# A change to a kernel

A Trainium2 kernel in raw Bass. Each change is traced through the code before it is run; then its result is given, and at the end why.

## The inputs

From the reference program:

~~~python
D_MODEL = 1024
BATCH = 1
SEQ = 512
DEPTH = 2
HEAD_DIM = 64
N_HEADS = D_MODEL // HEAD_DIM
SB_HEADS = N_HEADS // 2
NSA_HEADS = N_HEADS - SB_HEADS
NSA_KV_GROUPS = 2
FOX_HEADS = N_HEADS
CMP_LEN = 32
CMP_STRIDE = 16
SEL_LEN = 64
SEL_TOP = 16
WINDOW = 512
N_BRANCH = 3
Q_BLOCK = 128
ROPE_THETA = 500000.0
ROT_DIM = HEAD_DIM // 4
D_FF = 256 * ((8 * D_MODEL // 3 + 255) // 256)
CONV_WIDTH = 3
NORM_EPS = 1e-6
N_EVEN = (DEPTH + 1) // 2
N_ODD = DEPTH // 2
SB_W = SB_HEADS * HEAD_DIM
NSA_QW = NSA_HEADS * HEAD_DIM
NSA_KVW = NSA_KV_GROUPS * HEAD_DIM
EVEN_SPLITS = (SB_W, SB_W, SB_W, NSA_QW) + (NSA_KVW,) * 6 + (NSA_HEADS * N_BRANCH,)
EVEN_IN = sum(EVEN_SPLITS)
FOX_W = FOX_HEADS * HEAD_DIM
ODD_SPLITS = (FOX_W, FOX_W, FOX_W, FOX_HEADS)
ODD_IN = sum(ODD_SPLITS)
N_ATT_HEADS = 8
ATT_W = N_ATT_HEADS * HEAD_DIM
N_IDX_HEADS = 4
IDX_DIM = HEAD_DIM
INDEX_TOPK_MAX = 256
D_SSM = D_MODEL
SSM_HEAD_DIM = 64
N_SSM_HEADS = D_SSM // SSM_HEAD_DIM
N_GROUPS = 2
def setup_inputs(seed=0):
    out = dict(first_inputs(seed))
    for name, value in second_inputs(seed + 1).items():
        if name != "x":
            out[name + "_2"] = value
    return out
def setup_inputs(seed=0):
    import zlib
    import numpy as np
    out = dict(_drawn_inputs(seed))
    spreads = {}
    factors = {'attn_norm': 3.016,
     'ev_cmp_pos_k': 8.0,
     'ffn_conv_b': 3.983,
     'final_norm': 2.742,
     'b_ada_2': 2.801,
     'norm_g_2': 3.016,
     'conv_b_2': 8.0,
     'd_skip_2': 3.855,
     'ssm_norm_g_2': 4.88}
    for name, (base, spread) in spreads.items():
        noise = np.random.default_rng([zlib.crc32(name.encode()), seed]).standard_normal(out[name].shape)
        drawn = base * np.exp(spread * noise) if base else spread * noise
        out[name] = jnp.asarray(drawn.astype(out[name].dtype))
    for name, factor in factors.items():
        out[name] = (out[name] * factor).astype(out[name].dtype)
    return out
~~~

## The kernel

This version passes the check below. Parts that the changes do not touch are left out, as marked.

~~~python
from collections.abc import Iterator
from contextlib import ExitStack
import numpy as np
import concourse.bass as bass
from concourse import mybir
F32 = mybir.dt.float32
F32R = mybir.dt.float32r
BF16 = mybir.dt.bfloat16
ALU = mybir.AluOpType
ACT = mybir.ActivationFunctionType
AX = mybir.AxisListType
P = 128
D = 1024
KD = D // P
SEQ = 512
NT = SEQ // P
DH = 64
SCALE = DH ** -0.5
# ... lines 19 to 24 left out
NCMP = 31
CMP_LEN = 32
CMP_STRIDE = 16
TOPK = 128
RAW = 5
# ... lines 30 to 35 stand in the diff
    first = 2 * n if n < 2 else n + 2
    return [(layer, j // KD, j % KD) for j in range(first, first + (2 if n < 2 else 1))]
def stream():
# ... lines 39 to 42 left out
    def proj(name, layer, start, width):
        for i in range(0, width, P):
            full(name, layer, list(range(start + i, start + min(i + P, width))))
    def tall(name, layer, kt, first=0):
# ... lines 47 to 105 left out
def vec_layout():
    at, n = {}, 0
# ... lines 108 to 116 left out
        at[name, layer] = n
# ... lines 118 to 126 left out
        table[name] = (n, w)
# ... lines 128 to 134 left out
def constants():
# ... lines 136 to 149 left out
    def rope(rot, theta, pos):
# ... lines 151 to 159 left out
        for base in (0, DH):
            for j in range(DH):
                if j < half:
                    src, s = j + half, -1.0
                elif j < rot:
                    src, s = j - half, 1.0
# ... lines 166 to 193 left out
    return f, b, rot
def finish(steps):
# ... lines 196 to 201 stand in the diff
            steps = [f(eng) if f else iter(()) for f in functions]
            for i in order:
                next(steps[i], None)
# ... lines 205 to 211 stand in the diff
    def __getitem__(self, at):
        p, part, k, f = at
        return self.parts[part][p, k, f]
class Signal:
    def __init__(self, sem, known, final=False):
        self.sem, self.known, self.count, self.at = sem, known or {}, 0, {}
        self.final = final
    def mark(self, key=None, n=1):
        self.count += n
        assert key is None or key not in self.at, key
        self.at[key] = self.count
        return self.sem, n
    def __getitem__(self, key):
        return self.sem, self.known.get(key, 1) if not self.final else self.known[key]
class Banks:
    def __init__(self, places, signals, known):
        self.places, self.signals, self.known = places, signals, known or {}
        self.at, self.drained, self.last, self.turn, self.panel_of = {}, {}, {}, {}, {}
        self.last_panel = self.known.get("panel_of")
    def take(self, pe, key, pool=ALL_BANKS):
        n = self.turn.get(pool, 0)
        self.turn[pool] = n + 1
        place = pool[n % len(pool)]
        if place in self.last:
            name, count = self.known["drained"][self.last[place]] if self.known else (next(iter(self.signals)), 1)
            pe.wait_ge(self.signals[name].sem, count)
        self.last[place] = key
        self.at[key] = place
        return self.places[place]
# ... lines 241 to 245 left out
def build(nc, ins, out, known=None, final=False):
# ... lines 247 to 254 left out
    with ExitStack() as ctx:
# ... lines 256 to 260 left out
        hT = sb("hT", [P, 2, KD, SEQ], F32R)
# ... lines 262 to 268 left out
        arena = sb("arena", [P, ARENA])
# ... lines 270 to 275 left out
        filled, act_made, dve_made, pool_made = (signals[n] for n in SIGNALS)
        places = dict(enumerate(psum))
        places[NBANK] = mean_bank
        banks = Banks(places, signals, known)
# ... lines 280 to 290 left out
        def col(name, layer, k=0, parts=P):
            o = VEC[name, layer] + k
            return vec[0:parts, o:o + 1]
        class Area:
            def __init__(self, base=0):
                self.at = base
            def take(self, *shape):
                n = int(np.prod(shape))
                a = arena[:, self.at:min(self.at + n, ARENA)]
                self.at += n
                assert self.at <= ARENA, self.at
                if len(shape) == 2:
                    a = a.rearrange("p (a b) -> p a b", a=shape[0])
                elif len(shape) == 3:
                    a = a.rearrange("p (a b c) -> p a b c", a=shape[0], b=shape[1])
                return a
            def take_r(self, *shape):
                at = self.at
                self.take(int(np.prod(shape)))
                a = arena_r[:, at:self.at]
                if len(shape) == 2:
                    return a.rearrange("p (a b) -> p a b", a=shape[0])
                return a.rearrange("p (a b c) -> p a b c", a=shape[0], b=shape[1])
            def take16(self, n):
                a = arena[:, self.at:self.at + n // 2].bitcast(BF16)
                self.at += n // 2
                return a
# ... lines 318 to 334 left out
        def landed(eng, panel):
            eng.wait_ge(panel_landed[panel % RAW], 16 * (panel // RAW + 1))
        def tile_of(pe):
# ... lines 338 to 341 left out
            if kinds[panel] == "split":
                if j == 0:
                    pe.wait_ge(*dve_made["w_lo", panel])
                slot = place[panel] % PARTS
                return (wparts[:, slot, 0, j, :], wparts[:, slot, 1, j, :]), ends
            if j == 0:
# ... lines 348 to 353 stand in the diff
                if ready:
                    pe.wait_ge(*ready(k))
                last = k == rows - 1
                mm(pe, bank[:, :], lhsT=hi, rhs=rhs[:, 0, k, :], start=(k == 0), stop=False)
# ... lines 358 to 363 stand in the diff
            bank = banks.take(pe, (key, "nat", n))
            for t in range(NT):
                tp(pe, bank[:, t * width:(t + 1) * width], src[0:width, t * P:(t + 1) * P], ident[0:width, 0:width],
                   done=(key, "nat", n) if t == NT - 1 else None)
        def turned_bank(key, n, width=P):
            return banks[key, "nat", n][:, 0:NT * width].rearrange("p (t w) -> p t w", t=NT)
        split_at = {"act": 0, "dve": 0}
        def keep_up(eng, who, key):
            if banks.last_panel is None:
                return
            end = banks.last_panel[key]
            upto = place[end] + PARTS - 1
            while split_at[who] <= min(upto, len(splits) - 1):
                i = split_at[who]
                p = splits[i]
                if any(k != "split" for k in kinds[end + 1:max(end, p - RAW) + 1]):
                    return
                split_at[who] += 1
                slot = i % PARTS
                if who == "act":
                    landed(eng, p)
                    if i >= PARTS:
                        eng.wait_ge(*filled["panel", splits[i - PARTS]])
                    eng.activation(wparts[:, slot, 0, :, :], ring[:, p % RAW, :, :], ACT.Copy)\
                       .then_inc(*act_made.mark(("w_hi", p)))
                else:
                    eng.wait_ge(*act_made["w_hi", p])
                    eng.tensor_tensor(wparts[:, slot, 1, :, :], ring[:, p % RAW, :, :],
                                      wparts[:, slot, 0, :, :].bitcast(F32), ALU.subtract)\
                       .then_inc(*dve_made.mark(("w_lo", p)))
        def act_bank(act, key):
            keep_up(act, "act", key)
            act.wait_ge(*filled[key])
# ... lines 397 to 399 left out
        def act_hi(act, dst, src, key):
            act.activation(dst, src, ACT.Copy).then_inc(*act_made.mark((key, "hi")))
        def dve_lo(dve, hi, lo, src, key):
            dve.wait_ge(*act_made[key, "hi"])
            dve.tensor_tensor(lo, src, hi.bitcast(F32), ALU.subtract).then_inc(*dve_made.mark((key, "lo")))
        def act_square(act, key, src, k, waits):
# ... lines 406 to 409 left out
            act.activation(hv[:, k % 4, :], src[:, k, :], ACT.Square).then_inc(*act_made.mark((key, "sq", k)))
# ... lines 411 to 414 left out
        def dve_inverse(dve, key, r, bank, last):
            dve.wait_ge(*filled[last])
            dve.tensor_scalar(r, bank, EPS, None, ALU.add).then_inc(*dve_made.mark((key, "eps")))
# ... lines 418 to 422 left out
        def norm(key, gain, free=None, mod=None, to_x=False):
            def act_part(act):
# ... lines 425 to 427 left out
                if free is not None:
                    act.wait_ge(*free)
# ... lines 430 to 438 left out
            def dve_part(dve):
                dve_inverse(dve, key, rstd[:, 0, :], mean_bank[:, :], (key, "m", KD - 1))
                dve.wait_ge(*act_made[key, "rstd"])
                if free is not None:
                    dve.wait_ge(*free)
                for k in range(KD + 1):
                    if k < KD:
                        g = col(*gain, k) if mod is None else mod[0](k)
                        if k >= 4 and not to_x:
                            dve.wait_ge(*dve_made[(key, k - 4), "lo"])
# ... lines 449 to 452 left out
                    if k and not to_x:
                        j = k - 1
                        hi, lo = hT[:, 0, j, :], hT[:, 1, j, :]
                        if mod is None:
                            dve_lo(dve, hi, lo, hv[:, j % 4, :], (key, j))
                        else:
                            dve.wait_ge(*act_made[(key, j), "hi"])
                            dve.scalar_tensor_tensor(out=lo, in0=hv[:, j % 4, :], scalar=mod[1](j),
                                                     in1=hi.bitcast(F32), op0=ALU.add, op1=ALU.subtract)\
                               .then_inc(*dve_made.mark(((key, j), "lo")))
            return act_part, pe_part, dve_part
        def h_at(key):
            return lambda k: dve_made[(key, k), "lo"]
        def softmax_maps(key, maps, Pb, PT, mx, sm, ready, two=ALL_BANKS, out=ALL_BANKS):
            M = len(maps)
            on_act = [i % 2 == 0 for i in range(M)]
            def pe_part(pe):
                for w in ready:
                    pe.wait_ge(*w)
# ... lines 472 to 477 stand in the diff
                        mm(pe, bank[:, 0:W], lhsT=m["q"], rhs=m["k"], start=True, stop=not extra,
# ... lines 479 to 484 left out
                    if 2 <= i < M + 2:
                        j = i - 2
                        m = maps[j]
                        n = m["width"] // P
                        pe.wait_ge(*act_made[key, "p", j])
                        bank = banks.take(pe, (key, "t", j), two)
                        for t in range(n):
                            tp(pe, bank[:, t * P:(t + 1) * P], Pb[:, j % 3, t * P:(t + 1) * P], ident,
                               done=(key, "t", j) if t == n - 1 else None)
                    if i >= 3:
                        j = i - 3
# ... lines 496 to 501 stand in the diff
                               stop=(t == n - 1), done=(key, "o", j) if t == n - 1 else None)
                    yield
            def act_part(act):
                for i in range(M + 3):
                    if i < M:
                        W = maps[i]["width"]
# ... lines 508 to 510 left out
                        act.activation(Pb[:, i % 3, 0:W], banks[key, "s", i][:, 0:W], ACT.Exp, bias=mx(i),
# ... lines 512 to 523 left out
            def dve_part(dve):
                for i in range(M + 3):
# ... lines 526 to 538 left out
                            dve.tensor_tensor(sm(j), sm(j), maps[j]["gate"], ALU.mult)\
# ... lines 540 to 549 left out
                    if i >= 3:
# ... lines 551 to 553 left out
                        dve.wait_ge(*dve_made[key, "gated" if m["gate"] is not None else "inv", j])
                        o = banks[key, "o", j][:, 0:DH]
                        if m["add"] is not None:
                            dve.wait_ge(*m["add"])
                            dve.scalar_tensor_tensor(out=m["out"], in0=o, scalar=sm(j), in1=m["out"], op0=ALU.mult,
                                                     op1=ALU.add).then_inc(*dve_made.mark((key, "out", j)))
# ... lines 560 to 565 left out
        def turned(key, src, dst, n, waits, free=()):
# ... lines 567 to 591 left out
        def turned_parts(key, src, dst, waits):
            def pe_part(pe):
                for w in waits:
                    pe.wait_ge(*w)
                for k in range(KD):
                    bank = banks.take(pe, (key, k))
                    for t in range(NT):
                        tp(pe, bank[:, t * P:(t + 1) * P], src[:, t, k * P:(k + 1) * P], ident,
# ... lines 600 to 606 left out
                    dve_lo(dve, dst[:, 0, k, :], dst[:, 1, k, :], banks[key, k][:, :], (key, k))
                    banks.drain((key, k), "dve_made")
# ... lines 609 to 615 stand in the diff
            def pe_after(pe, i):
                it = items[i]
                if it["kind"] == "rope":
                    rope_parts(it["key"], it["n"], it["dst"], table)[0](pe)
                elif it["kind"] == "turn":
# ... lines 621 to 630 stand in the diff
                    w = it.get("width", P)
                    act.wait_ge(*filled[it["key"], "nat", it["n"]])
                    act.activation(it["dst"], turned_bank(it["key"], it["n"], w), it["func"])\
                       .then_inc(*act_made.mark((it["key"], "turned", it["n"])))
                    banks.drain((it["key"], "nat", it["n"]), "act_made")
# ... lines 636 to 645 stand in the diff
                            j = turns.index(i)
# ... lines 647 to 660 stand in the diff
                if it["kind"] == "rope":
                    rope_parts(key, n, it["dst"], table)[1](dve, rtmp[:, ropes.index(i) % 2, :])
                elif it["kind"] == "turn" and "func" not in it:
                    dve.wait_ge(*filled[key, "nat", n])
                    dve.tensor_copy(it["dst"], turned_bank(key, n, it.get("width", P)))\
                       .then_inc(*dve_made.mark((key, "turned", n)))
                    banks.drain((key, "nat", n), "dve_made")
                elif it["kind"] == "own":
                    it["do"](dve)
# ... lines 670 to 678 stand in the diff
        def back_to_x(key, src, rows, ready, nxt, gate=None):
            def pe_part(pe):
                for n in range(KD):
                    pe_linear(pe, key, n, src, rows, ready if n == 0 else None)
# ... lines 683 to 692 left out
        def dve_residual(dve, key, gate=None):
# ... lines 694 to 705 left out
        def act_conv_start(act, key, n, cv, w, b, free):
            act_bank(act, (key, n))
            for f in free:
                act.wait_ge(*f)
            act.activation(cv, banks[key, n][:, :], ACT.Identity, bias=b, scale=w)\
               .then_inc(*act_made.mark((key, "tap", n)))
        def dve_conv_taps(dve, key, n, cv, ws):
            keep_up(dve, "dve", (key, n))
            dve.wait_ge(*act_made[key, "tap", n])
            for j, w in enumerate(ws):
                s = j + 1
                if j:
                    dve.wait_ge(*dve_made[key, "taps", n, j - 1])
                dve.scalar_tensor_tensor(out=cv[:, s:SEQ], in0=banks[key, n][:, 0:SEQ - s], scalar=w,
                                         in1=cv[:, s:SEQ], op0=ALU.mult, op1=ALU.add)\
                   .then_inc(*dve_made.mark((key, "taps", n, j)))
            banks.drain((key, n), "dve_made")
        def rope_parts(key, n, dst, table, width=SEQ):
# ... lines 724 to 729 left out
            def dve_part(dve, tmp):
# ... lines 731 to 736 left out
                dve.tensor_tensor(dst, dst, tmp, ALU.add).then_inc(*dve_made.mark((key, "roped", n)))
            return pe_part, dve_part
        prog = {"act": [], "pe": [], "dve": [], "pool": []}
        def then(parts=None, **kw):
            if parts is not None:
                for e, f in zip(("act", "pe", "dve", "pool"), parts):
                    prog[e].append(f)
            for e, f in kw.items():
                prog[e].append(f)
        A = Area()
# ... lines 747 to 750 left out
        def all_consts(eng):
            eng.wait_ge(const_landed, 48)
        then(pe=pe_start, act=all_consts, dve=all_consts, pool=all_consts)
# ... lines 754 to 759 left out
        A = Area()
# ... lines 761 to 769 left out
        B = Area(A.at)
        kvc = B.take(2, SEQ)
        kin = B.take(2, CMP_LEN, NCMP)
        rtmp = B.take(2, SEQ)
        cpx, cpt = B.take(256), B.take(2, SEQ)
        vt = B.take(2, SEQ)
        Pb, PT = A.take(3, SEQ), A.take(3, SEQ)
# ... lines 777 to 780 left out
        items = [item("kvc", n, "copy", kvc[:, n, :]) for n in range(2)]
# ... lines 782 to 790 left out
        then(dve=dve_rot)
        then(project(items, h_at("h0"), rtmp, vt, ROPE8))
        def dve_kin(dve):
            for n, name in enumerate(("pos_k", "pos_v")):
# ... lines 795 to 797 left out
                for half in range(2):
                    ls = slice(half * CMP_STRIDE, (half + 1) * CMP_STRIDE)
                    first = half * CMP_STRIDE
                    src = kvc[:, n, first:first + NCMP * CMP_STRIDE].rearrange("p (c l) -> p l c", l=CMP_STRIDE)
                    dve.tensor_tensor(kin[:, n, ls, :], src, pos[:, ls, :], ALU.add)\
                       .then_inc(*dve_made.mark(("kin", n, half)))
        then(dve=dve_kin)
# ... lines 805 to 826 left out
        then(pe=pe_compress, act=act_compress, dve=dve_compress)
# ... lines 828 to 830 left out
        def pe_cmp(pe):
            pe.wait_ge(*dve_made["kcr", "roped", 0])
# ... lines 833 to 906 left out
        then(pe=pe_cmp, act=act_cmp, dve=dve_cmp)
        def small_cols(base, i, n=3):
            return small[:, base + i % n:base + i % n + 1]
        maps = []
        for b in range(2):
            for h in range(8):
                g, c = divmod(h, 4)
                r = slice(DH * g, DH * g + DH)
                for qt in range(NT):
                    W = (qt + 1) * P
                    maps.append(dict(
# ... lines 918 to 921 left out
                        gate=gates[:, qt, 3 * h + 1 + b:3 * h + 2 + b],
                        add=dve_made["cout", qt] if b == 0 else dve_made["nsa", "out", h * NT + qt]))
# ... lines 924 to 1021 left out
        then(act=lambda act: keep_up(act, "act", ("mix0", 0)), dve=lambda dve: keep_up(dve, "dve", ("mix0", 0)))
# ... lines 1023 to 1027 left out
        def ffn(layer, nxt, hfree, arena_free):
            key = f"f{layer}"
            then(norm(key, ("ffn_norm", layer), hfree))
            A = Area()
# ... lines 1032 to 1073 left out
            def parts(first):
# ... lines 1075 to 1086 left out
                def act_part(act):
                    if first == 0:
                        act.wait_ge(*arena_free)
                    for n in chunks:
                        if n > first:
                            act_g(act, n - 1)
                        free = [act_made[(key, "a"), "silu", n - 3]] if n >= 3 else []
                        act_conv_start(act, (key, "a"), n, cv[:, n % 3, :], col("conv_w", (layer, 2), n),
                                       col("conv_b", layer, n), free)
                        act.wait_ge(*dve_made[(key, "a"), "taps", n, 1])
                        if n >= 3:
                            act.wait_ge(*dve_made[(key, "g", n - 3), "lo"])
                        act.activation(sl[:, n % 3, :], cv[:, n % 3, :], ACT.Silu)\
                           .then_inc(*act_made.mark(((key, "a"), "silu", n)))
                        keep_up(act, "act", ((key, "b"), n))
                    act_g(act, chunks[-1])
                def dve_part(dve):
                    def lo(n):
                        dve_lo(dve, gT[:, 0, n % FH, :], gT[:, 1, n % FH, :], sl[:, n % 3, :], (key, "g", n))
                    for n in chunks:
# ... lines 1107 to 1110 left out
                        dve.wait_ge(*act_made[(key, "a"), "silu", n])
# ... lines 1112 to 1128 left out
        def act_rot(act):
            act.wait_ge(*dve_made["nq", "roped", 3])
            act.dma_start(rot[:, :, :].rearrange("p a b -> p (a b)"), rot_in[:, 2 * SEQ:4 * SEQ]).then_inc(rot_landed, 16)
        then(act=act_rot)
        then(norm("h1", ("attn_norm", 1), filled[("f0", "b"), FC - 1]))
        A = Area()
        q1, k1 = A.take(KD, SEQ), A.take(KD, SEQ)
        v1 = A.take(NT, D)
        onat1 = A.take(NT, D)
        Pb1, PT1 = A.take(3, SEQ), A.take(3, SEQ)
# ... lines 1139 to 1141 left out
        vt1 = A.take(2, SEQ)
        oT1 = Area().take_r(2, KD, SEQ)
        def act_f(act):
# ... lines 1145 to 1147 left out
            act.activation(lf[0:16, :], lf[0:16, :], ACT.Exp, scale=-1.0).then_inc(*act_made.mark("f2"))
# ... lines 1149 to 1156 left out
        def dve_cum(dve):
# ... lines 1158 to 1175 left out
            dve.tensor_copy(parts3[64:80, :], rest[0:16, :]).then_inc(*dve_made.mark("lo"))
        items = [item("f", 0, "own", do=dve_f)]
        for c in range(KD):
# ... lines 1179 to 1185 stand in the diff
            r = slice(DH * (h % 2), DH * (h % 2) + DH)
            for qt in range(NT):
                W = (qt + 1) * P
                maps.append(dict(
                    q=q1[r, h // 2, qt * P:W], k=k1[r, h // 2, 0:W], width=W,
# ... lines 1191 to 1199 stand in the diff
        then(norm("xn", ("final_norm", 0), to_x=True))
        then(act=lambda act: [act_square(act, "L0h", xT, k, [dve_made["xn", "scaled", k]]) for k in range(KD)],
             pe=lambda pe: [pe_mean(pe, "L0h", k) for k in range(KD)])
        ROPE32 = ("perm32", rot[:, 0, :], rot[:, 1, :])
        def block2(l, nxt, hfree, arena_free):
            K = f"L{l}"
            hk = K + "h"
            then(norm(hk, None, hfree,
                      mod=(lambda k: gsc[:, 8 * l + k:8 * l + k + 1],
                           lambda k: mod[:, 24 * l + k:24 * l + k + 1])))
            A = Area()
            qi, ki = A.take(2, SEQ), A.take(SEQ)
            q, k_ = A.take(4, SEQ), A.take(SEQ)
            v = A.take(NT, DH)
            wi = A.take(NT, 4)
            xbc_at = A.at
            xbc = A.take(12, SEQ)
            oT_at = A.at
            oT = A.take(4, SEQ)
            gate_at = A.at
            mask = A.take16(3 * SEQ)
            dts = A.take(4, SEQ)
# ... lines 1222 to 1228 stand in the diff
            PT = A.take(3, SEQ)
            xw = lambda j, n: col("xconv_w", (l, j), n)
            def dve_dt(dve):
                dve.wait_ge(*filled[K + "dt", 0])
                dve.tensor_scalar(dts[0:16, 0, :], banks[K + "dt", 0][0:16, :], col("dt_bias", l, 0, 16), None,
                                  ALU.add).then_inc(*dve_made.mark(K + "dtb"))
# ... lines 1235 to 1251 stand in the diff
                act.wait_ge(*act_made[K + "d1"])
                act.activation(t, t, ACT.Exp, scale=-1.0).then_inc(*act_made.mark(K + "d2"))
                act.wait_ge(*act_made[K + "d2"])
# ... lines 1255 to 1272 stand in the diff
                   .then_inc(*dve_made.mark(K + "dt"))
                dve.wait_ge(*dve_made[K + "dt"])
                dve.tensor_scalar(t, dt, small[0:16, 160:161], -1.0, ALU.mult, ALU.mult)\
                   .then_inc(*dve_made.mark(K + "adt"))
                dve.wait_ge(*dve_made[K + "adt"])
                for c in range(NT):
# ... lines 1279 to 1287 stand in the diff
                    W = (qt + 1) * P
                    for h in range(4):
# ... lines 1290 to 1293 left out
            def act_index(act):
                for qt in range(1, NT):
                    W = (qt + 1) * P
                    for h in range(4):
                        i = (qt - 1) * 4 + h
                        act.wait_ge(*filled[K + "ix", qt, h])
                        if i >= 2:
                            act.wait_ge(*dve_made[K + "sc", (i - 2) // 4 + 1, (i - 2) % 4])
                        act.activation(relu[:, i % 2, 0:W], banks[K + "ix", qt, h][:, 0:W], ACT.Relu, scale=SCALE)\
                           .then_inc(*act_made.mark((K + "relu", qt, h)))
                        banks.drain((K + "ix", qt, h), "act_made")
            def dve_index(dve):
                for qt in range(1, NT):
                    W = (qt + 1) * P
                    sc = score[:, qt - 1, 0:W]
                    for h in range(4):
                        i = (qt - 1) * 4 + h
                        dve.wait_ge(*act_made[K + "relu", qt, h])
                        w = wi[:, qt, h:h + 1]
                        if h == 0:
                            j = dve.tensor_scalar(sc, relu[:, i % 2, 0:W], w, None, ALU.mult)
                        else:
                            dve.wait_ge(*dve_made[K + "sc", qt, h - 1])
# ... lines 1317 to 1322 stand in the diff
                    dve.wait_ge(*pool_made[K + "adm", qt])
                    for r in range(TOPK // 8):
                        if r:
                            dve.wait_ge(*dve_made[K + "rep", qt, r - 1])
# ... lines 1327 to 1332 stand in the diff
            def pool_index(pool):
                for qt in range(1, NT):
                    d = score[:, qt - 1, qt * P:(qt + 1) * P]
                    pool.wait_ge(*dve_made[K + "sc", qt, 3])
# ... lines 1337 to 1342 stand in the diff
                for qt in range(NT):
                    W = (qt + 1) * P
                    if qt == 0:
                        ms = [(identb, cstb("causal"), 0, ())]
                    else:
                        ms = [(identb, mask[:, (qt - 1) * SEQ:(qt - 1) * SEQ + W], 0, (dve_made[K + "mask", qt],))]
# ... lines 1349 to 1356 stand in the diff
            st = A.take(3, D)
            bn = hv[:, 0:2, :].rearrange("p a (t w) -> p (a t) w", t=2)
            cbt = hv[:, 2:4, :]
            B = Area()
            xds, eb, dg, ce = (B.take(2, SEQ) for _ in range(4))
# ... lines 1362 to 1365 left out
            def pe_ssd(pe):
                for n in range(12):
                    pe.wait_ge(*act_made[K + "xbc", "silu", n])
# ... lines 1369 to 1404 left out
                def spread(h):
                    bank = banks.take(pe, (K + "bc", h))
                    mm(pe, bank[:, :], lhsT=ident[0:16, h:h + 1].to_broadcast([16, P]), rhs=dts[0:16, 3, :], start=True,
                       stop=True, done=(K + "bc", h))
# ... lines 1409 to 1454 left out
            def dve_ssd(dve):
# ... lines 1456 to 1463 left out
                dve.wait_ge(*filled[K + "nat", 0])
                b = banks[K + "nat", 0]
                dve.tensor_copy(natd.rearrange("p a t c -> p (a t c)"), b[:, 0:192]).then_inc(*dve_made.mark(K + "nat0"))
                banks.drain((K + "nat", 0), "dve_made")
                dve.wait_ge(*dve_made[K + "nat0"])
                n1 = natd[:, 1, :, :].rearrange("p t c -> p (t c)")
                dve.tensor_scalar(n1, n1, -1.0, None, ALU.mult).then_inc(*dve_made.mark(K + "nat"))
# ... lines 1471 to 1482 left out
                for t in range(NT - 1):
# ... lines 1484 to 1490 left out
                    for g in range(2):
# ... lines 1492 to 1496 left out
                        else:
# ... lines 1498 to 1505 left out
                            dve.tensor_tensor(dst, dst, bank, ALU.add).then_inc(*dve_made.mark((K + "st", t, g)))
# ... lines 1507 to 1542 left out
            A = Area(gate_at)
            sg = A.take(2, 2, SEQ)
            at = A.at
# ... lines 1546 to 1669 left out
        A = Area()
# ... lines 1671 to 1697 left out
        then(pe=pe_back, act=act_back, dve=dve_back)
# ... lines 1699 to 1701 left out
        def _(sp):
            for i in range(n_panels):
                if i >= RAW:
                    old = i - RAW
                    kind = kinds[old]
# ... lines 1707 to 1711 left out
        def _(act):
# ... lines 1713 to 1720 left out
        def _(pe):
# ... lines 1722 to 1724 left out
        def _(dve):
# ... lines 1726 to 1728 left out
        def _(pool):
# ... lines 1730 to 1771 left out
    for name, src in (("pos_k", "ev_cmp_pos_k"), ("pos_v", "ev_cmp_pos_v")):
# ... lines 1773 to 1777 left out
def kernel(**inputs):
# ... lines 1779 to 1785 left out
    def program(known, final=False):
        nc = bacc.Bacc("TRN2", target_bir_lowering=False, num_devices=1)
        ins = [nc.dram_tensor(n + "_dram", a.shape, mybir.dt.from_np(a.dtype), kind="ExternalInput").ap()
               for n, a in arrays.items()]
        out = nc.dram_tensor("out_dram", (SEQ, D), F32, kind="ExternalOutput").ap()
        return nc, build(nc, ins, out, known, final)
    _, known = program(None)
    _, known = program(known)
    nc, _ = program(known, final=True)
    r = run(nc, [{n + "_dram": a for n, a in arrays.items()}], core_ids=[0])
    return np.asarray(r.results[0]["out_dram"]).reshape(1, SEQ, D)
~~~

## The check

Each version is built for the chip and then run in the instruction-level simulator with its race detector on. The run must end, and the outputs must be finite and agree with the reference within bounds. A version can fail by a data race, a semaphore race, a deadlock, NaN or inf, wrong values, a read of memory that it has not written, or a refusal by the build. The simulator fills memory that was never written with NaN and refuses most reads of bytes that still belong to an earlier tile. The race detector takes semaphore waits and drains, with what follows from them, as order. Queue order serves between TensorE's matmuls and transposes, except in the row-tile case below; on another engine it does not order a compute instruction's write after an earlier compute instruction's read, whatever the distance. It also counts as data races, when nothing orders them, two engines on one PSUM bank and 32-partition quadrant, reads included; two matmuls from different row tiles of one tiling mode into one bank and quadrant; and two Pool instructions in which different Q7 cores both read or both write the same 16 partitions, the cores being counted from each operand's start partition. A wait on an engine's compute instruction covers its earlier compute instructions. Most reads of SBUF or PSUM bytes last written under another tensor's name are refused, padding included.

## Change 1, to the kernel above

~~~diff
--- before.py
+++ after.py
@@ -30,6 +30,7 @@
 PARTS = 3
 ARENA = 22850
 NBANK = 7
+EARLY = 8
 ALL_BANKS = tuple(range(NBANK))
 LAYERS = 2
 def ada_steps(layer, n):
@@ -196,6 +197,11 @@
     if isinstance(steps, Iterator):
         for _ in steps:
             pass
+def spread(a, b):
+    order = []
+    for i in range(a):
+        order += [0] + [1] * ((i + 1) * b // a - i * b // a)
+    return order
 def alternate(order, *parts):
     def program(functions):
         def run(eng):
@@ -205,7 +211,15 @@
             for rest in steps:
                 finish(rest)
         return run
-    return [program(functions) for functions in zip(*parts)]
+    return [program([p[i] if i < len(p) else None for p in parts]) for i in range(4)]
+def one_after_the_other(*parts):
+    def program(functions):
+        def run(eng):
+            for f in functions:
+                if f:
+                    yield from f(eng)
+        return run
+    return [program([p[i] if i < len(p) else None for p in parts]) for i in range(4)]
 class Pair:
     def __init__(self, hi, lo):
         self.parts = hi, lo
@@ -348,6 +362,8 @@
                 landed(pe, panel)
             return ring[:, panel % RAW, j, :], ends
         def pe_linear(pe, key, n, rhs, rows, ready):
+            finish(pe_linear_steps(pe, key, n, rhs, rows, ready))
+        def pe_linear_steps(pe, key, n, rhs, rows, ready):
             bank = banks.take(pe, (key, n))
             for k in range(rows):
                 (hi, lo), ends = tile_of(pe)
@@ -358,6 +374,8 @@
                 mm(pe, bank[:, :], lhsT=hi, rhs=rhs[:, 1, k, :], start=False, stop=False)
                 mm(pe, bank[:, :], lhsT=lo, rhs=rhs[:, 0, k, :], start=False, stop=last,
                    done=(key, n) if last else None, ends=ends)
+                if k in (2, 5):
+                    yield
             banks.panel_of[key, n] = (tile_no[0] - 1) // KD
         def pe_turn(pe, key, n, src, width=P):
             pe.wait_ge(*act_made[key, "T", n])
@@ -472,6 +490,8 @@
                 for i in range(M + 3):
                     if i < M:
                         m = maps[i]
+                        for w in m.get("before", ()):
+                            pe.wait_ge(*w)
                         bank = banks.take(pe, (key, "s", i), two)
                         W = m["width"]
                         extra = m["masks"]
@@ -496,6 +516,8 @@
                         m = maps[j]
                         n = m["width"] // P
                         pe.wait_ge(*(act_made if on_act[j] else dve_made)[key, "pt", j])
+                        if "value" in m:
+                            pe.wait_ge(*m["value"])
                         bank = banks.take(pe, (key, "o", j), out)
                         for t in range(n):
                             mm(pe, bank[:, 0:DH], lhsT=PT[:, j % 3, t * P:(t + 1) * P], rhs=m["v"](t), start=(t == 0),
@@ -609,7 +631,7 @@
             return act_part, pe_part, dve_part
         def lo_of(key):
             return lambda k: dve_made[(key, k), "lo"]
-        def project(items, ready, rtmp, vt, table=None):
+        def project(items, ready, rtmp, vt, table=None, vt_free=None):
             turns = [i for i, it in enumerate(items) if it["kind"] == "turn"]
             slot = {i: j % 2 for j, i in enumerate(turns)}
             ropes = [i for i, it in enumerate(items) if it["kind"] == "rope"]
@@ -621,10 +643,14 @@
                     pe_turn(pe, it["key"], it["n"], vt[:, slot[i], :], it.get("width", P))
             def pe_part(pe):
                 for i, it in enumerate(items):
-                    pe_linear(pe, it["key"], it["n"], hT, KD, ready if i == 0 else None)
-                    if i:
-                        pe_after(pe, i - 1)
+                    linear = pe_linear_steps(pe, it["key"], it["n"], hT, KD, ready if i == 0 else None)
+                    for step in range(3):
+                        next(linear, None)
+                        if i and step == 0:
+                            pe_after(pe, i - 1)
+                        yield
                 pe_after(pe, len(items) - 1)
+                yield
             def act_after(act, i):
                 it = items[i]
                 if it["kind"] == "turn" and "func" in it:
@@ -636,10 +662,13 @@
             def act_part(act):
                 for i, it in enumerate(items):
                     key, n, kind = it["key"], it["n"], it["kind"]
-                    if kind == "own":
-                        keep_up(act, "act", (key, n))
-                    else:
-                        act_bank(act, (key, n))
+                    keep_up(act, "act", (key, n))
+                    yield
+                    if i:
+                        act_after(act, i - 1)
+                    yield
+                    if kind != "own":
+                        act.wait_ge(*filled[key, n])
                         mark = {"copy": (key, n), "rope": (key, "raw", n), "turn": (key, "T", n)}[kind]
                         w = it.get("width", P)
                         if kind == "turn":
@@ -647,14 +676,16 @@
                             if j >= 2:
                                 prev = items[turns[j - 2]]
                                 act.wait_ge(*filled[prev["key"], "nat", prev["n"]])
+                            elif vt_free is not None:
+                                act.wait_ge(*vt_free)
                             dst, src = vt[0:w, slot[i], :], banks[key, n][0:w, :]
                         else:
                             dst, src = it["dst"], banks[key, n][:, :]
                         act.activation(dst, src, ACT.Copy, scale=it.get("scale", 1.0)).then_inc(*act_made.mark(mark))
                         banks.drain((key, n), "act_made")
-                    if i:
-                        act_after(act, i - 1)
+                    yield
                 act_after(act, len(items) - 1)
+                yield
             def dve_after(dve, i):
                 it = items[i]
                 key, n = it["key"], it["n"]
@@ -670,9 +701,13 @@
             def dve_part(dve):
                 for i, it in enumerate(items):
                     keep_up(dve, "dve", (it["key"], it["n"]))
+                    yield
                     if i:
                         dve_after(dve, i - 1)
+                    yield
+                    yield
                 dve_after(dve, len(items) - 1)
+                yield
             return act_part, pe_part, dve_part
         def item(key, n, kind, dst=None, **kw):
             return dict(key=key, n=n, kind=kind, dst=dst, **kw)
@@ -1179,7 +1214,7 @@
             items += [item("q1", c, "copy", q1[:, c, :], scale=SCALE), item("k1", c, "copy", k1[:, c, :]),
                       item("v1", c, "turn", v1[:, :, c * P:(c + 1) * P])]
         then(act=lambda act: act.wait_ge(*filled[("f0", "y"), KD - 1]), dve=lambda dve: dve.wait_ge(*filled[("f0", "y"), KD - 1]))
-        then(project(items, h_at("h1"), None, vt1))
+        then(project(items[:4], h_at("h1"), None, vt1))
         then(act=act_f, dve=dve_cum)
         maps = []
         for h in range(16):
@@ -1191,9 +1226,12 @@
                     masks=[(cstb("selneg")[0:96, h:h + 1].to_broadcast([96, P]), parts3[0:96, 0:W], 0, ()),
                            (identb, cstb("causal"), qt * P, ())],
                     v=lambda t, h=h: v1[:, t, h * DH:(h + 1) * DH],
-                    out=onat1[:, qt, h * DH:(h + 1) * DH], gate=None, add=None))
-        then(softmax_maps("fox", maps, Pb1, PT1, lambda i: small_cols(32, i), lambda i: small_cols(36, i, 6),
-                          [dve_made["v1", "turned", KD - 1], dve_made["lo"]]))
+                    out=onat1[:, qt, h * DH:(h + 1) * DH], gate=None, add=None,
+                    before=(act_made["q1", h // 2], act_made["k1", h // 2]), value=dve_made["v1", "turned", h // 2]))
+        fox = softmax_maps("fox", maps, Pb1, PT1, lambda i: small_cols(32, i), lambda i: small_cols(36, i, 6),
+                           [dve_made["lo"]])
+        order = spread(9, 8) * (KD - 1) + [0] + [1] * (len(maps) + 3)
+        then(alternate(order, project(items[4:], None, None, vt1, vt_free=filled["v1", "nat", 0]), fox))
         then(turned_parts("ot1", onat1, oT1, [dve_made["fox", "out", 63]]))
         then(back_to_x("mix1", oT1, KD, lo_of("ot1"), "f1"))
         ffn(1, "xn", filled["v1", KD - 1], filled["mix1", KD - 1])
@@ -1222,7 +1260,7 @@
             tops = A.take(16, 8)
             work = A.at
             score = A.take(3, SEQ)
-            cvb = Area(A.at).take(3, SEQ)
+            vt = Area(A.at).take(2, SEQ)
             onat = A.take(NT, 512)
             Pb = A.take(3, SEQ)
             rtmp = relu = Area(A.at).take(2, SEQ)
@@ -1235,17 +1273,43 @@
                 banks.drain((K + "dt", 0), "dve_made")
             items = [item(K + "qi", n, "rope", qi[:, n, :]) for n in range(2)]
             items += [item(K + "ki", 0, "rope", ki), item(K + "wi", 0, "turn", wi, width=4, scale=0.5)]
-            items += [item(K + "q", n, "rope", q[:, n, :], scale=SCALE) for n in range(4)]
-            items += [item(K + "k", 0, "rope", k_), item(K + "v", 0, "turn", v, width=DH)]
-            items += [item(K + "dt", 0, "own", do=dve_dt)]
+            later = [item(K + "q", n, "rope", q[:, n, :], scale=SCALE) for n in range(4)]
+            later += [item(K + "k", 0, "rope", k_), item(K + "v", 0, "turn", v, width=DH)]
+            later += [item(K + "dt", 0, "own", do=dve_dt)]
             then(act=lambda act: act.wait_ge(*arena_free), dve=lambda dve: dve.wait_ge(*arena_free))
             if l == 0:
                 then(dve=lambda dve: dve.wait_ge(rot_landed, 32))
-            then(project(items, h_at(hk), rtmp, cvb, ROPE32))
-            def pe_in(pe):
-                for n in range(12):
-                    pe_linear(pe, K + "xbc", n, hT, KD, None)
-            def act_in(act):
+            then(project(items, h_at(hk), rtmp, vt, ROPE32))
+            def conv(first, end, silu_now):
+                def pe_conv(pe):
+                    for n in range(first, end):
+                        linear = pe_linear_steps(pe, K + "xbc", n, hT, KD, None)
+                        for _ in range(3):
+                            next(linear, None)
+                            yield
+                def silu(act, n):
+                    act.wait_ge(*dve_made[K + "xbc", "taps", n, 2])
+                    act.activation(xbc[:, n, :], xbc[:, n, :], ACT.Silu).then_inc(*act_made.mark((K + "xbc", "silu", n)))
+                def act_conv(act):
+                    for n in range(first, end):
+                        keep_up(act, "act", (K + "xbc", n))
+                        yield
+                        if n > first and silu_now:
+                            silu(act, n - 1)
+                        yield
+                        act_conv_start(act, K + "xbc", n, xbc[:, n, :], xw(3, n), col("xconv_b", l, n), ())
+                        yield
+                    for n in (end - 1,) if silu_now else reversed(range(first, end)):
+                        silu(act, n)
+                def dve_conv(dve):
+                    for n in range(first, end):
+                        keep_up(dve, "dve", (K + "xbc", n))
+                        yield
+                        yield
+                        dve_conv_taps(dve, K + "xbc", n, xbc[:, n, :], [xw(2, n), xw(1, n), xw(0, n)])
+                        yield
+                return act_conv, pe_conv, dve_conv, None
+            def act_dt(act):
                 t = dts[0:16, 1, :]
                 act.wait_ge(*dve_made[K + "dtb"])
                 act.activation(t, dts[0:16, 0, :], ACT.Abs).then_inc(*act_made.mark(K + "d1"))
@@ -1255,18 +1319,12 @@
                 act.activation(t, t, ACT.Ln, bias=1.0).then_inc(*act_made.mark(K + "d3"))
                 act.activation(small[0:16, 160:161], col("a_log", l, 0, 16), ACT.Exp)\
                    .then_inc(*act_made.mark(K + "ea"))
-                for n in range(12):
-                    free = [act_made[K + "xbc", "silu", n - 3]] if n >= 3 else [filled[K + "v", "nat", 0]]
-                    act_conv_start(act, K + "xbc", n, cvb[:, n % 3, :], xw(3, n), col("xconv_b", l, n), free)
-                    act.wait_ge(*dve_made[K + "xbc", "taps", n, 2])
-                    act.activation(xbc[:, n, :], cvb[:, n % 3, :], ACT.Silu)\
-                       .then_inc(*act_made.mark((K + "xbc", "silu", n)))
                 for t in range(NT):
                     s = slice(t * P, (t + 1) * P)
                     act.wait_ge(*dve_made[K + "acs", t])
                     act.activation(dts[0:16, 2, s], dts[0:16, 3, s], ACT.Exp, scale=-1.0,
                                    bias=dts[0:16, 3, t * P + P - 1:t * P + P]).then_inc(*act_made.mark((K + "ds", t)))
-            def dve_in(dve):
+            def dve_dt_sums(dve):
                 dt, t, acs = dts[0:16, 0, :], dts[0:16, 1, :], dts[0:16, 3, :]
                 dve.wait_ge(*act_made[K + "ea"])
                 dve.scalar_tensor_tensor(out=dt, in0=dt, scalar=0.0, in1=t, op0=ALU.max, op1=ALU.add)\
@@ -1279,9 +1337,6 @@
                     s = slice(c * P, (c + 1) * P)
                     dve.tensor_tensor_scan(acs[:, s], cst("ones")[0:16, :], t[:, s], 0.0, ALU.mult, ALU.add)\
                        .then_inc(*dve_made.mark((K + "acs", c)))
-                for n in range(12):
-                    dve_conv_taps(dve, K + "xbc", n, cvb[:, n % 3, :], [xw(2, n), xw(1, n), xw(0, n)])
-            then(pe=pe_in, act=act_in, dve=dve_in)
             def pe_index(pe):
                 pe.wait_ge(*dve_made[K + "ki", "roped", 0])
                 for qt in range(1, NT):
@@ -1317,6 +1372,8 @@
                             j = dve.scalar_tensor_tensor(out=sc, in0=relu[:, i % 2, 0:W], scalar=w, in1=sc,
                                                          op0=ALU.mult, op1=ALU.add)
                         j.then_inc(*dve_made.mark((K + "sc", qt, h)))
+            def dve_top(dve):
+                dve.wait_ge(*dve_made[K + "sc", NT - 1, 3])
                 for qt in range(1, NT):
                     W = (qt + 1) * P
                     sc = score[:, qt - 1, 0:W]
@@ -1327,6 +1384,7 @@
                         dve.max(tops[:, r, :], sc).then_inc(*dve_made.mark((K + "top", qt, r)))
                         dve.wait_ge(*dve_made[K + "top", qt, r])
                         dve.match_replace(sc, tops[:, r, :], sc, TAKEN).then_inc(*dve_made.mark((K + "rep", qt, r)))
+                        yield
                     dve.wait_ge(*dve_made[K + "rep", qt, TOPK // 8 - 1])
                     dve.tensor_scalar(mask[:, (qt - 1) * SEQ:(qt - 1) * SEQ + W], sc, TAKEN / 2, NEG, ALU.is_gt,
                                       ALU.mult).then_inc(*dve_made.mark((K + "mask", qt)))
@@ -1337,6 +1395,11 @@
                     pool.affine_select(out=d, in_=d, compare_op=ALU.is_ge, fill=NEG, base=0, pattern=[[-1, P]],
                                        channel_multiplier=1).then_inc(*pool_made.mark((K + "adm", qt)))
             then(pe=pe_index, act=act_index, dve=dve_index, pool=pool_index)
+            rounds = (NT - 1) * TOPK // 8
+            then(alternate(spread(3 * len(later) + 1 + 3 * EARLY, rounds),
+                           one_after_the_other(project(later, None, rtmp, vt, ROPE32), conv(0, EARLY, True)),
+                           (None, None, dve_top)))
+            then(act=act_dt, dve=dve_dt_sums)
             maps = []
             for h in range(8):
                 r = slice(DH * (h % 2), DH * (h % 2) + DH)
@@ -1349,8 +1412,9 @@
                     maps.append(dict(q=q[r, h // 2, qt * P:W], k=k_[r, 0:W], width=W, masks=ms,
                                      v=lambda t: v[:, t, :], out=onat[:, qt, h * DH:(h + 1) * DH],
                                      gate=None, add=None))
-            then(softmax_maps(K + "dsa", maps, Pb, PT, lambda i: small_cols(32, i), lambda i: small_cols(36, i, 6),
-                              [dve_made[K + "v", "turned", 0], dve_made[K + "k", "roped", 0]]))
+            dsa = softmax_maps(K + "dsa", maps, Pb, PT, lambda i: small_cols(32, i), lambda i: small_cols(36, i, 6),
+                               [dve_made[K + "v", "turned", 0], dve_made[K + "k", "roped", 0]])
+            then(alternate(spread(3 * (12 - EARLY) + 1, len(maps) + 3), conv(EARLY, 12, False), dsa))
             then(turned(K + "ot", onat, oT, 4, [dve_made[K + "dsa", "out", 31]]))
             A = Area(work)
             xd = A.take(NT, D)
~~~

### Trace

1. The diff in its order:
 - Constant `EARLY = 8`; new top-level `spread(a, b)`, which builds an order list.
 - `alternate` now returns four programs. `one_after_the_other` is new.
 - `pe_linear` becomes `pe_linear_steps`, yielding at k = 2 and 5 with its PSUM bank held.
 - `softmax_maps` gains `before` and `value` waits.
 - `project` yields on PE, ACT and DVE, three times per item plus once. `vt_free` is new.
 - Fox: `items[:4]` run first, the rest are interleaved with the fox maps.
 - Block2: `cvb` goes, `vt` (2 x SEQ) takes its place. The convolution runs in place in `xbc` and is cut into `conv(0, 8)` and `conv(8, 12)`.
 - dt work moves to `act_dt` and `dve_dt_sums`. `dve_top` is split from `dve_index`.
 - `project(later)` and `conv(0, 8)` alternate with `dve_top`; `conv(8, 12)` alternates with `dsa`.

2. Names. Does the inner `def spread(h)` shadow the new `spread`? It sits inside `pe_ssd`, one level below block2, so block2's calls reach the top-level function. `alternate` reads `p[i] if i < len(p) else None`, which suits three-part tuples and the `None` of the Pool part. `run` in `one_after_the_other` contains a yield, so it is an iterator even with only None functions.

3. Step counts. `pe_linear_steps` over 8 rows yields at k=2 and k=5; the third `next` ends it and writes `panel_of`. Project gives 3*7+1 = 22 steps for `later`, conv gives 3*8 = 24, sum 46, which matches `3 * len(later) + 1 + 3 * EARLY`. `dve_top` gives 3*16 = 48, matching `rounds`. The final Silu runs in `finish`. Weight tiles are still consumed as qi, ki, wi, q, k, v, dt, xbc, since index work takes none.

4. `vt` in block2. The wi turn puts 4 partitions in slot 0, and the v turn in `later` is again slot 0 with no `vt_free`. Can ACT overwrite `vt` while PE still reads it? ACT has waited `filled[K + "ix", 3, 3]` in `act_index`, a PE increment later than the wi transposes, and a wait covers earlier ones. Closed.

5. `rtmp` and `relu` share bytes. DVE writes `rtmp` for q after reading `relu` in `dve_index`. In the order [0, 1, ...], `dve_top` opens with `dve.wait_ge(*dve_made[K + "sc", NT - 1, 3])` in the first turn of part 1, before the first `dve_after`, which is in project's second step for item 1. The order begins 0,1, so that wait is met first. `PT` also lies here: its writers follow `filled` waits, and PE waited `k roped` first. Closed.

6. In-place convolution. ACT writes `xbc[:, n, :]` as the tap, DVE waits `tap`, each tap waits for the one before, and Silu waits `taps n, 2`. In `conv(8, 12, False)` Silu runs 11, 10, 9, 8 with its marks counted in that order, so each consumer's wait count is right.

7. Banks under fox. A linear now holds its bank over three steps. `take` is round robin: `place = pool[n % len(pool)]`, with 7 places in ALL_BANKS and one turn counter shared by everything using that pool. A full fox step takes three banks: s, t, o. `spread(9, 8)` gives [0], then eight times [0, 1].
 - q: first step, `pe_after` of the previous v takes 1, no fox step, second step, one fox step takes 3, third step: 4 takes while open.
 - k: two fox steps between first and third, 6 takes. The previous item is a copy, so `pe_after` takes none.
 - v: also 6.
 The seventh later take would return to the open bank, and it comes only after the third step. The fit is exact; closed with no slack.

8. The same count for `alternate(spread(3 * (12 - EARLY) + 1, len(maps) + 3), conv(EARLY, 12, False), dsa)`. Here a = 13 and b = 32+3 = 35. Step i adds (i+1)*35//13 - i*35//13: 2, 3, 3, ... The order starts 0,1,1, 0,1,1,1, 0,1,1,1. Both parts use ALL_BANKS: `pe_linear_steps` calls `banks.take(pe, (key, n))`, and dsa is built with default `two` and `out`. Let conv's n=8 take turn T, place p:
 - conv step 1: take T, matmuls k=0..2, yield.
 - dsa i=0: s0 takes T+1. dsa i=1: s1 takes T+2.
 - conv step 2: k=3..5, yield.
 - dsa i=2: s2 takes T+3, t0 takes T+4.
 - dsa i=3: s3 takes T+5, t1 takes T+6, o0 takes T+7, which is p again since 7 mod 7 = 0.
 The linear's k=6 and 7 are still to come in conv step 3, behind this on the PE queue.

9. What does the T+7 take wait for? `self.last[place]` is (K+"xbc", 8), so PE waits for `known["drained"]` of that key. The drain is `banks.drain((key, n), "dve_made")` at the end of `dve_conv_taps`, i.e. the count after the last tap of n=8. Those taps wait `act_made[key, "tap", 8]`, and `act_conv_start` goes through `act_bank`, which waits `filled[(key, 8)]`. That increment is on the `done` of the linear's last matmul, at k=7. PE cannot issue it until the wait passes, as the wait stands ahead of it on the same queue.

10. Can other DVE increments satisfy the count? It is the cumulative count at the n=8 taps in DVE program order, and DVE cannot pass `act_made[..., "tap", 8]`, which stands before it. No. Does the middle of the run differ? For n=9, five or six full dsa steps lie within the linear, about 15 or more takes, so the same holds. The first instance is met already in layer 0 of block2.

11. Does a builder pass catch or change it? The printed `take` only emits a wait with a recorded count. Nothing printed skips a held bank, so the wait stands in the final program.

12. The first alternate of block2 pairs the linears with `dve_top`, which takes no bank, so no cycle arises there. Weighing: aliasing and naming suspicions close, and fox fits exactly. The dsa interleave has PE waiting for a drain that depends on PE's own later matmul, on every schedule. The forecast is that the run stops in block2's dsa section with PE, ACT and DVE waiting on each other.

Verdict before the run: it deadlocks (chance of passing: 4 in 100).

### Result

The version failed with a data race.

~~~text
RaceCondition: Single-core race (core 0)
READ(arena) without proper synchronization with prior op WRITE(arena) which is DVE instruction #1257, but this READ is only synchronized with DVE instructions through #1256.
Prior Instruction I-20892 : DVE TensorCopy wait:S[bank_filled]>=816 out=[dt.float32@arena_set+4352:[[22850, 128], [1, 16]]] in=[dt.float32@bank2_set:[[512, 128], [1, 16]]]  update:S[dve_made]++1
Current Instruction I-20894 : DVE TensorScalarPtr wait:S[act_made]>=839 out=[dt.float32@arena_set+15504:[[22850, 128], [1, 256]]] in=[dt.float32@arena_set+20624:[[22850, 128], [1, 256]], dt.float32@arena_set+4356:[[22850, 128], [1, 1]]] op0=AluOpType.mult reverse0=False op1=AluOpType.bypass reverse1=False apply_transpose=False is_tensor_scalar_addr=False is_scalar_tensor_tensor=False is_tensor_tensor_scan=False negate_second_output=False  update:S[dve_made]++1
~~~

## Trying a fix

The message's prior write, at arena 4352 with 16 columns, is DVE's copy of the turned `wi`; the current instruction is `tensor_scalar` in `dve_index`, qt 1, h 0, reading `wi[:, 1, 0:1]` at 4356. It waits only for `act_made` 839, the relu, and DVE is covered through #1256, one short of #1257: `ki` roped, which `pe_index` awaits, precedes the `wi` copy. Moving q, k, v and dt into `later` removed the DVE work and waits between them. DVE must wait for `wi` turned; once before its index loop serves every read. Steps 8 and 9 hold too: between the first and third steps of `xbc` 8, five `dsa` steps take ten banks and the seventh closes a cycle. That interleave must allow at most six takes.

~~~diff
--- before.py
+++ after.py
@@ -1359,4 +1359,5 @@
                         banks.drain((K + "ix", qt, h), "act_made")
             def dve_index(dve):
+                dve.wait_ge(*dve_made[K + "wi", "turned", 0])
                 for qt in range(1, NT):
                     W = (qt + 1) * P
@@ -1415,5 +1416,5 @@
             dsa = softmax_maps(K + "dsa", maps, Pb, PT, lambda i: small_cols(32, i), lambda i: small_cols(36, i, 6),
                                [dve_made[K + "v", "turned", 0], dve_made[K + "k", "roped", 0]])
-            then(alternate(spread(3 * (12 - EARLY) + 1, len(maps) + 3), conv(EARLY, 12, False), dsa))
+            then(alternate(([0, 1, 0, 1, 0] + [1] * 6) * (12 - EARLY), conv(EARLY, 12, False), dsa))
             then(turned(K + "ot", onat, oT, 4, [dve_made[K + "dsa", "out", 31]]))
             A = Area(work)
~~~

The new wait orders all `wi` reads after the copy, whose mark DVE has already issued. The new order puts two `dsa` steps inside each linear, at most six takes, so the seventh follows its last matmul. Each of four linears carries eight `dsa` steps; `finish` runs the closing Silus and the last three steps. The fit has no spare bank. Left-out readers of `xbc` might rely on Silu 11 coming last, which is the main remaining risk. Chance of passing: 80 in 100.

The patched version passed the check.

The pass confirms that the two hunks together leave no race and no deadlock that the check finds; the patched version was not run on a chip. The wait cures the `wi` read and takes back no part of the change. The new order keeps convolution and `dsa` interleaved, though less evenly, with two `dsa` steps inside each linear. No run tested either hunk alone, so the deadlock was never seen; it is inferred from the printed code. The forecast's doubt about left-out readers of `xbc` brought no failure.

## Why change 1 failed

A DVE read of bytes that DVE wrote needs a wait that covers the write or an explicit drain; queue order does not serve, and a wait that leads back to an earlier DVE mark stops short of it. In the passing kernel q, k, v and dt work followed `wi`, and DVE waits on later marks of its own, such as `dve.wait_ge(*dve_made[K + "dt"])`, covered the copy.

For the interleave, the rule is that between a linear's own take and its last matmul, at most six further takes from the seven-place rotation may stand on PE, whichever part makes them. The next take waits for a drain that needs the linear's own last matmul, which stands behind that wait on the PE queue. Before the change `pe_linear` ran whole, so no take fell inside it.

The Trainium skill's VectorE page says DRAIN does not make a same-engine read-after-write safe, and a `[P,1]` scalar operand was measured stale. Here the relu wait adds delay, so a stale value on a chip is possible but not shown.

The trace in hindsight. No step checked the read of `wi` in `dve_index`. Step 4 looked at the `wi` turn only for its slot in `vt`, step 3 looked at the order of the items only for weight tiles, and step 5 closed DVE ordering for `rtmp`, `relu` and `PT` alone. Listing the operands of the first `dve_index` instruction against its one wait would have shown the gap.

Step 12 then forecast that the run would stop in `dsa`, and the verdict named a deadlock; both were wrong about this run, since the index work comes before `dsa` and the race stopped it there. Steps 8 and 9 recount correctly, so a second fault is likely real, but no run reached it unpatched: the first run stopped at the race, and the patched version already had the new order.

To carry over. When a change removes work or waits between a write and a read of the same bytes on one engine, and that engine's queue order does not serve, check every operand of the reader, `[P,1]` scalars included, for a wait that covers the write.
